# A change to a kernel

A Trainium2 kernel in raw Bass. Each change is traced through the code before it is run; then its result is given, and at the end why.

## The inputs

From the reference program:

~~~python
D_MODEL = 1024
BATCH = 1
SEQ = 512
DEPTH = 1
HEAD_DIM = 64
NA_HEADS = 8
NB_HEADS = 8
NB_KV_HEADS = 2
GRID_W = 64
NA_KH_MAX = 8
NA_KW = 16
WIN = 128
BLOCK = 128
ROPE_THETA = 10000.0
D_FF = 2816
EPS = 1e-6
WIDTH_A = NA_HEADS * HEAD_DIM
WIDTH_BQ = NB_HEADS * HEAD_DIM
WIDTH_BKV = NB_KV_HEADS * HEAD_DIM
D_IN = 3 * WIDTH_A + WIDTH_BQ + 2 * WIDTH_BKV + 2 * D_MODEL
SPLITS = (WIDTH_A, 2 * WIDTH_A, 3 * WIDTH_A,
          3 * WIDTH_A + WIDTH_BQ,
          3 * WIDTH_A + WIDTH_BQ + WIDTH_BKV,
          3 * WIDTH_A + WIDTH_BQ + 2 * WIDTH_BKV,
          3 * WIDTH_A + WIDTH_BQ + 2 * WIDTH_BKV + D_MODEL)
DEPTH_2 = 2
N_MIXERS = 2
CONV_K = 4
M_INNER = 2 * D_MODEL
M_HEADS = 4
M_DV = M_INNER // M_HEADS
M_DK = M_DV // 2
M_CHUNK = 64
R_WIDTH = 3 * D_MODEL // 2
R_BLOCKS = 8
R_BS = R_WIDTH // R_BLOCKS
LRU_C = 8.0
N_A = (DEPTH_2 + 1) // 2
N_B = DEPTH_2 // 2
_drawn_inputs = setup_inputs
def setup_inputs(seed=0):
    out = dict(first_inputs(seed))
    for name, value in second_inputs(seed + 1).items():
        if name != "x":
            out[name + "_2"] = value
    return out
def setup_inputs(seed=0):
    import zlib
    import numpy as np
    out = dict(_drawn_inputs(seed))
    spreads = {}
    factors = {'ffn1_norm': 3.975,
     'mix_norm': 8.0,
     'na_rpb': 5.038,
     'sink_logit': 8.0,
     'ffn2_norm': 4.755,
     'm_conv_b_2': 3.162,
     'm_b_i_2': 64.0,
     'm_skip_2': 3.59,
     'r_b_a_2': 55.734,
     'r_b_x_2': 29.102,
     'm_norm_w_2': 3.101}
    for name, (base, spread) in spreads.items():
        noise = np.random.default_rng([zlib.crc32(name.encode()), seed]).standard_normal(out[name].shape)
        drawn = base * np.exp(spread * noise) if base else spread * noise
        out[name] = __import__('jax').numpy.asarray(drawn.astype(out[name].dtype))
    for name, factor in factors.items():
        out[name] = (out[name] * factor).astype(out[name].dtype)
    return out
~~~

## The kernel

This version passes the check below. Parts that the changes do not touch are left out, as marked.

~~~python
from contextlib import ExitStack, contextmanager
import concourse.bass as bass
from concourse import mybir
F32 = mybir.dt.float32
F32R = mybir.dt.float32r
ACT = mybir.ActivationFunctionType
ALU = mybir.AluOpType
AX_X = mybir.AxisListType.X
P = 128
T = 512
D = 1024
DC = D // P
UB = 8
F_CHUNKS = 22
HD = 64
SCALE = HD ** -0.5
# ... lines 17 to 21 left out
RG_CHUNKS = 12
KEY_COL0 = (0, 8, 24, 32)
# ... lines 24 to 36 stand in the diff
U_HEAD0 = U_GATES + 1
U_PAIR0 = U_HEAD0 + M_HEADS * U_HEAD
U_ROUT = U_PAIR0 + 4 * U_PAIR
U_END = U_ROUT + 2 * DC
U_ALL = U_END + 3
G_FFN = 2 * F_CHUNKS + DC
# ... lines 43 to 48 stand in the diff
G_HEAD0 = G_GATES + 1
G_HEAD = 24
# ... lines 51 to 56 left out
V_SINK = 56
# ... lines 58 to 62 left out
V_ALL = V_PAIR + 4 * V_PER_PAIR
GATE_BLOCKS = [(0, 0), (1, 0), (0, 1), (1, 1), (2, 1), (1, 2), (2, 2)]
class Lin:
    def __init__(self, c, m=0, i=None):
        self.c, self.m, self.i = c, m, i
    def __add__(self, k):
        return Lin(self.c + k, self.m, self.i)
    def v(self, scale=1):
        return self.c * scale if self.i is None else self.i * (self.m * scale) + self.c * scale
    def half(self):
        return Lin(self.c // 2, self.m // 2, self.i)
    @property
    def slot(self):
        assert self.m % 2 == 0
        return self.c % 2
def of_head(i):
    return (lambda c, m: Lin(c, m, i)) if i is not None else (lambda c, m: Lin(c + m * (M_HEADS - 1)))
class Steps:
    def __init__(self, engine, sem):
        self.engine, self.sem, self.at = engine, sem, Lin(0)
    def __call__(self, ins):
        ins.then_inc(self.sem, 1)
        self.at = self.at + 1
    def wait(self):
        self.engine.wait_ge(self.sem, self.at.v())
# ... lines 88 to 94 left out
def build_program(nc, x_in, w_in, vec_in, bias_in, rope_in, maskb_in, ident_in, sel_in, causal_in, out):
    ctx = ExitStack()
    with ctx:
        def sb(name, shape, dt=F32, scope=ctx):
            return scope.enter_context(nc.sbuf_tensor(name, shape, dt))
        def sem(name):
            return ctx.enter_context(nc.semaphore(name))
        x = sb("x", [P, DC, T])
        rstd = sb("rstd", [P, T])
# ... lines 104 to 106 left out
        w_raw = sb("w_raw", [P, 2, UB * P])
        w_hi = sb("w_hi", [P, 2, UB * P], F32R)
        w_lo = sb("w_lo", [P, 2, UB * P], F32R)
        u_hi = sb("u_hi", [P, DC, T], F32R)
        u_lo = sb("u_lo", [P, DC, T], F32R)
        vecs = sb("vecs", [P, V_ALL])
        ones = sb("ones", [P, P])
        ident = sb("ident", [P, P])
        eps = sb("eps", [P, 1])
        with ExitStack() as s:
# ... lines 117 to 122 left out
        with ExitStack() as s:
            ya_hi = sb("ya_hi", [P, 4, T], F32R, s)
# ... lines 125 to 154 stand in the diff
            a_col = sb("a_col", [P, 4, 4], F32, s)
            a_head = sb("a_head", [P, 4], F32, s)
# ... lines 157 to 162 left out
            with ExitStack() as s2:
                g_rows = [sb(f"g_row{k}", [4, T], F32, s2) for k in range(10)]
# ... lines 165 to 173 left out
            pre = sb("pre", [P, 2, T], F32, s)
# ... lines 175 to 178 left out
        with ExitStack() as s:
# ... lines 180 to 189 left out
            decay = sb("decay", [P, 3, T], F32, s)
            tanh = sb("tanh", [P, 3, T], F32, s)
# ... lines 192 to 198 stand in the diff
        tab_loaded = sem("tab_loaded")
        ident_loaded = sem("ident_loaded")
# ... lines 201 to 204 left out
        hi_ready = sem("hi_ready")
        lo_ready = sem("lo_ready")
        unit_used = sem("unit_used")
        bank_read = sem("bank_read")
# ... lines 209 to 223 left out
        v_moved = sem("v_moved")
        cos_ready = sem("cos_ready")
        rotated = sem("rotated")
        bias_loaded = [sem("bias_loaded0"), sem("bias_loaded1")]
        scored = sem("scored")
        biased = sem("biased")
        row_max_ready = sem("row_max_ready")
        exp_ready = sem("exp_ready")
        prob_ready = sem("prob_ready")
        transposed = sem("transposed")
        prob_t_ready = sem("prob_t_ready")
        attended = sem("attended")
        att_hi_ready = sem("att_hi_ready")
        att_lo_ready = sem("att_lo_ready")
        sig_ready = sem("sig_ready")
        merged_ready = sem("merged_ready")
        merged_hi_ready = sem("merged_hi_ready")
        merged_lo_ready = sem("merged_lo_ready")
# ... lines 242 to 289 left out
        out_ready = sem("out_ready")
        stored = sem("stored")
# ... lines 292 to 305 stand in the diff
                sp.dma_start(w_raw[:, k, :], w_in[k]).then_inc(raw_loaded[k], 16)
            with sp.Fori(1, U_ALL // 2) as i:
                for k in range(2):
                    sp.wait_ge(lo_ready, i * 2 + (k - 1))
                    sp.dma_start(w_raw[:, k, :], w_in[bass.ds(i * 2 + k, 1)].rearrange("a p c -> (a p) c"))\
# ... lines 311 to 316 left out
        def _(pe):
            def product(o, pairs, n, last_of_unit=False, start=True, stop=True):
                ins = None
                for k, (b, hi, lo) in enumerate(pairs):
                    wh = w_hi[:, n.slot, b * P:(b + 1) * P]
                    wl = w_lo[:, n.slot, b * P:(b + 1) * P]
                    nc.tensor.matmul(o, wh, hi, start=start and k == 0, stop=False)
                    nc.tensor.matmul(o, wh, lo, start=False, stop=False)
                    ins = nc.tensor.matmul(o, wl, hi, start=False, stop=stop and k == len(pairs) - 1)
                if last_of_unit:
                    ins.then_inc(unit_used, 1)
                return ins
            def unit_ready(n):
                pe.wait_ge(lo_ready, (n + 1).v())
            def bank_free(g):
                pe.wait_ge(bank_read, (g + 1).v())
# ... lines 333 to 348 left out
            def ffn(f, q, nu, u0, g0):
# ... lines 350 to 357 left out
                with pe.Fori(0, DC // 2) as i:
                    for e in range(2):
                        n, g = Lin(u0 + 2 * F_CHUNKS + 3 * e, 6, i), Lin(g0 + 2 * F_CHUNKS + e, 2, i)
                        bank_free(g)
                        for part in range(3):
                            unit_ready(n + part)
                            ks = range(8 * part, min(8 * part + 8, F_CHUNKS))
# ... lines 365 to 374 left out
            for t in range(4):
                ins = nc.tensor.matmul(stat[:, t:t + 1], rstd[0:1, t * P:(t + 1) * P], ones[0:1, 0:1], start=True, stop=True)
            ins.then_inc(rcol_ready, 1)
            for part in range(4):
                n = Lin(U_MIX + 8 + part)
                unit_ready(n)
                for t in range(4):
                    tok = slice(t * P, (t + 1) * P)
                    for c in range(2):
# ... lines 384 to 387 left out
                        ins = nc.tensor.matmul(bank[3 + t][:, :], u_hi[:, k, tok], wl, start=False, stop=k == 7)
                ins.then_inc(unit_used, 1)
# ... lines 390 to 393 left out
            bank_free(g)
            for t in range(4):
                tok = slice(t * P, (t + 1) * P)
                for k in range(8):
                    wh, wl = w_hi[:, n.slot, k * P:(k + 1) * P], w_lo[:, n.slot, k * P:(k + 1) * P]
                    o = bank[g.slot][:, tok]
                    nc.tensor.matmul(o, u_hi[:, k, tok], wh, start=k == 0, stop=False)
                    nc.tensor.matmul(o, u_lo[:, k, tok], wh, start=False, stop=False)
                    ins = nc.tensor.matmul(o, u_hi[:, k, tok], wl, start=False, stop=k == 7)
            ins.then_inc(unit_used, 1)
            pe.wait_ge(bank_read, G_MIX + 14 + 2)
# ... lines 405 to 470 stand in the diff
            norm_stat(4)
            h0, gh0 = Lin(U_HEAD0), Lin(G_HEAD0)
# ... lines 473 to 476 left out
            for t in range(4):
                ins = nc.tensor.matmul(bank[3][:, 4 * t:4 * t + 4], g_rows[5][:, t * P:(t + 1) * P], ident[0:4, 0:4],
                                       start=True, stop=True)
            ins.then_inc(gates_pe, 1)
# ... lines 481 to 491 left out
            def head(i):
# ... lines 493 to 506 left out
                for si in range(4):
                    if si >= 2:
                        pe.wait_ge(sw_ready, of(si - 1, 4).v())
                    for e in range(2):
                        ins = nc.tensor.matmul(bank[3 + si % 2][:, si * P:T], k_m[:, e, si * P:(si + 1) * P],
                                               q_m[:, e, si * P:T], start=e == 0, stop=e == 1)
                    ins.then_inc(s_ready, 1)
                for part in range(2):
                    n = n0 + 9 + part
                    unit_ready(n)
                    for t in range(4):
                        tok = slice(t * P, (t + 1) * P)
                        for c in range(2):
# ... lines 520 to 524 left out
                            ins = nc.tensor.matmul(o, xm_hi[:, k, tok], wl, start=False, stop=k == 3)
# ... lines 526 to 529 left out
                for si in range(4):
                    ins = nc.tensor.matmul(bank[3][:, si * P:T], ones[:, :], sw[:, si, si * P:T], start=si == 0, stop=si == 3)
                ins.then_inc(den_ready, 1)
                for c in range(4):
                    for si in range(4):
                        ins = nc.tensor.matmul(bank[4 + c][:, si * P:T], v_m[:, si, c * P:(c + 1) * P],
# ... lines 536 to 597 left out
        def _(act):
# ... lines 599 to 604 left out
            def split_raw(n):
                act.wait_ge(raw_loaded[n.slot], (n.half() + 1).v(16))
                if n.i is not None or n.c >= 2:
                    act.wait_ge(unit_used, (n + (-1)).v())
                nc.scalar.activation(w_hi[:, n.slot, :], w_raw[:, n.slot, :], ACT.Copy).then_inc(hi_ready, 1)
            def norm_chunk(q, m, nu, gcol):
                act.wait_ge(sq_added, m.v() + 9 * q if m.i is not None else 9 * q + m.c)
                if nu is not None:
                    col = vecs[:, bass.ds(m.v() + gcol, 1)] if m.i is not None else vecs[:, gcol + m.c:gcol + m.c + 1]
                    nc.scalar.activation(at_chunk(u_hi, m), at_chunk(x, m), ACT.Copy, scale=col).then_inc(u_hi_ready, 1)
                nc.scalar.activation(sq[:, m.slot:m.slot + 1, :], at_chunk(x, m), ACT.Square).then_inc(sq_ready, 1)
            def at_chunk(t, m):
                return t[:, bass.ds(m.v(), 1), :] if m.i is not None else t[:, m.c:m.c + 1, :]
            def norm_rms(q):
                act.wait_ge(stat_ready, q + 1)
                nc.scalar.activation(rms[:, :], stat[:, :], ACT.Sqrt, bias=eps[:, 0:1], scale=1.0 / D).then_inc(rms_ready, 1)
            def ffn(f, q, q_next, nu_next, gcol, u0, g0):
                norm_rms(q)
                act.preload_act_table(ACT.Silu)
                with act.Fori(0, F_CHUNKS) as i:
# ... lines 625 to 630 left out
                    nc.scalar.activation(hid_hi[:, bass.ds(i, 1), :], hid[:, :].unsqueeze(1), ACT.Copy).then_inc(hid_hi_ready, 1)
# ... lines 632 to 647 left out
            with act.Fori(0, 4) as i:
                for e in range(2):
                    split_raw(Lin(U_MIX + 2 + e, 2, i))
            for k in range(4):
                split_raw(Lin(U_MIX + 10 + k))
            act.wait_ge(rcol_copied, 1)
            for t in range(4):
                nc.scalar.activation(v_a[:, t, :], bank[3 + t][:, :], ACT.Copy, scale=rstd_col[:, t:t + 1]).then_inc(va_ready, 1)
            for k in range(5):
                split_raw(Lin(U_MIX + 14 + k))
            split_raw(Lin(U_MIX + 19))
            act.wait_ge(bank_read, G_MIX + 13 + 2)
            vb_bank = bank[Lin(G_MIX + 13).slot]
# ... lines 661 to 708 stand in the diff
                    act.wait_ge(bank_read, Lin(G_WOUT0 + e + 3, 2, i).v())
                    norm_chunk(2, Lin(e, 2, i), 2, V_FFN2)
# ... lines 711 to 716 left out
            split_raw(Lin(U_GATES + 2))
            act.wait_ge(f_abs_ready, 1)
            nc.scalar.activation(g_rows[3][:, :], g_rows[2][:, :], ACT.Exp, scale=-1.0).then_inc(gates_act, 1)
            act.wait_ge(gates_act, 1)
            nc.scalar.activation(g_rows[4][:, :], g_rows[3][:, :], ACT.Ln, bias=1.0).then_inc(gates_act, 1)
            def inner_hi(n, g, c):
                split_raw(n + 2)
                act.wait_ge(bank_read, (g + 3).v())
                nc.scalar.activation(xm_hi[:, c, :], xm[:, c, 3:T + 3], ACT.Copy).then_inc(xm_hi_ready, 1)
# ... lines 726 to 733 left out
            nc.scalar.activation(g_rows[9][:, :], g_rows[8][:, :], ACT.Exp, scale=-1.0).then_inc(gates_act, 1)
# ... lines 735 to 738 left out
            def head(i):
                of = of_head(i)
                n0, g0 = of(U_HEAD0, U_HEAD), of(G_HEAD0, G_HEAD)
                def gate_act_of(j, n, g):
                    split_raw(n + 2)
                    act.wait_ge(bank_read, (g + 3).v())
                    dst, f = (o_sig, ACT.Sigmoid) if j < 4 else (z_act, ACT.Silu)
                    nc.scalar.activation(dst[:, j % 4, :], pre[:, j % 2, :], f).then_inc(oz_ready, 1)
                act.wait_ge(unit_used, (n0 + 4).v())
                act.wait_ge(xc_ready, of(4, 4).v())
                for c in range(4):
                    nc.scalar.activation(xy_hi[:, c, :], xc[:, c, :], ACT.Copy).then_inc(xc_hi_ready, 1)
                gate_act_of(0, n0 + 4, g0 + 4)
                gate_act_of(1, n0 + 5, g0 + 5)
                for si in range(4):
                    act.wait_ge(w_arg, of(si + 1, 4).v())
                    nc.scalar.activation(sw[:, si, si * P:T], sw[:, si, si * P:T], ACT.Exp).then_inc(w_exp, 1)
# ... lines 756 to 855 left out
        def _(dve):
# ... lines 857 to 863 left out
            def at_chunk(t, m):
                return t[:, bass.ds(m.v(), 1), :] if m.i is not None else t[:, m.c:m.c + 1, :]
            def split_lo(n):
                dve.wait_ge(hi_ready, (n + 1).v())
                nc.vector.tensor_tensor(w_lo[:, n.slot, :], w_raw[:, n.slot, :], w_hi[:, n.slot, :].bitcast(F32), ALU.subtract)\
                  .then_inc(lo_ready, 1)
            def lo_part(dst, src, hi):
                return nc.vector.tensor_tensor(dst, src, hi.bitcast(F32), ALU.subtract)
            def unit_done(n):
                dve.wait_ge(unit_used, (n + 1).v())
# ... lines 874 to 912 left out
            def convolve(dst, src, w, b, c):
                step(nc.vector.tensor_scalar(dst, src[:, c, 0:T], w(0), b, ALU.mult, ALU.add))
                for j in range(1, 4):
                    step.wait()
                    ins = nc.vector.scalar_tensor_tensor(dst, src[:, c, j:j + T], w(j), dst, ALU.mult, ALU.add)
# ... lines 918 to 927 left out
            for m in range(4):
# ... lines 929 to 932 left out
                nc.vector.tensor_tensor(qk_a[:, m, :].rearrange("p (j r c) -> p j r c", j=4, r=8),
                                        bank[g.slot][:, :].rearrange(by_window, j=4, r=8),
                                        rstd[:, :].rearrange(by_window, j=4, r=8), ALU.mult).then_inc(bank_read, 1)
            with dve.Fori(0, 2) as i:
                for e in range(2):
# ... lines 938 to 940 left out
                    nc.vector.tensor_tensor(qk_a[:, bass.ds(i * 2 + e + 4, 1), :], bank[g.slot][:, :].unsqueeze(1),
                                            rstd[:, :].unsqueeze(1), ALU.mult).then_inc(bank_read, 1)
# ... lines 943 to 947 left out
            for k in range(5):
                n, g = Lin(U_MIX + 12 + k), Lin(G_MIX + 8 + k)
                split_lo(n + 2)
                unit_done(n)
                scaled(unrot[:, :], g).then_inc(bank_read, 1)
                dve.wait_ge(bank_read, (g + 3).v())
                for b in range(4):
                    s0, d0 = 32 * b, 32 * (b ^ 1)
                    step(nc.vector.tensor_tensor(rot_sin[d0:d0 + 32, :], unrot[s0:s0 + 32, :], rope[s0:s0 + 32, 1, :], ALU.mult))
                step.wait()
# ... lines 958 to 1030 stand in the diff
                    split_lo(n + 2)
                    unit_done(n)
                    add_to_x(Lin(e, 2, i), g, 1.0)
# ... lines 1034 to 1036 left out
            for m in range(DC):
                nc.vector.scalar_tensor_tensor(x[:, m, :], x[:, m, :], vecs[:, V_FINAL + m:V_FINAL + m + 1], rstd[:, :],
# ... lines 1039 to 1048 left out
            nc.vector.tensor_tensor(f_row[:, :], gb[32:36, :], rstd[32:36, :], ALU.mult).then_inc(bank_read, 1)
            step.wait()
# ... lines 1051 to 1053 left out
            step.wait()
# ... lines 1055 to 1059 left out
            def inner_lo(of, h, c):
                dve.wait_ge(xm_hi_ready, of(4 * h + c + 1, 4).v())
                lo_part(xm_lo[:, c, :], xm[:, c, 3:T + 3], xm_hi[:, c, :]).then_inc(xm_lo_ready, 1)
# ... lines 1063 to 1075 left out
            step.wait()
            step(nc.vector.tensor_tensor_scan(cum_f[:, :], f_abs[:, :], f_log[:, :], 0.0, ALU.mult, ALU.add))
            step.wait()
# ... lines 1079 to 1287 left out
            def rc_lo_part(c, k3):
                dve.wait_ge(rc_hi_ready, (k3 + (c + 1)).v())
                lo_part(rc_lo[:, c, :], rc[:, c, :], rc_hi[:, c, :]).then_inc(rc_lo_ready, 1)
# ... lines 1291 to 1311 left out
        def _(pool):
            step = Steps(pool, pool_step)
            def norm_sum(q):
# ... lines 1315 to 1317 left out
                for m in range(DC):
                    pool.wait_ge(sq_ready, DC * q + m + 1)
                    pool.wait_ge(sq_added, 9 * q + m + 1)
                    nc.gpsimd.tensor_tensor(sumsq[:, :], sumsq[:, :], sq[:, m % 2, :], ALU.add).then_inc(sq_added, 1)
            norm_sum(0)
            norm_sum(1)
# ... lines 1324 to 1331 stand in the diff
                if k > 0:
                    pool.wait_ge(rotated, k)
                nc.gpsimd.tensor_tensor(rot_cos[:, :], unrot[:, :], rope[:, 0, :], ALU.mult).then_inc(cos_ready, 1)
                if k == 0:
                    pool.wait_ge(va_ready, 4)
                if k < 4:
# ... lines 1338 to 1346 stand in the diff
            pool.dma_start(sel[:, :, :], sel_in).then_inc(sel_loaded, 16)
            pool.dma_start(causal[:, :], causal_in).then_inc(causal_loaded, 16)
            norm_sum(4)
            pool.wait_ge(causal_loaded, 16)
            with pool.Fori(0, M_HEADS) as i, step.turns(i, M_HEADS, 2):
# ... lines 1352 to 1356 left out
                step(nc.gpsimd.tensor_tensor(hsum[:, :], hh[:, 0, :], hh[:, 1, :], ALU.add))
                pool.wait_ge(h_ready, Lin(3, 4, i).v())
                step.wait()
                step(nc.gpsimd.tensor_tensor(hsum[:, :], hsum[:, :], hh[:, 2, :], ALU.add))
                pool.wait_ge(h_ready, Lin(4, 4, i).v())
                step.wait()
                nc.gpsimd.tensor_tensor(hsum[:, :], hsum[:, :], hh[:, 3, :], ALU.add).then_inc(h_summed, 1)
# ... lines 1364 to 1391 left out
def weight_stream(a):
    import numpy as np
    units = []
    def columns(w, c, rows=range(8)):
        units.append(blocks(w, [(r, c) for r in rows]))
    def ffn(gate_w, up_w, down_w):
# ... lines 1398 to 1400 left out
        for c in range(DC):
            for part in range(3):
                columns(down_w, c, range(8 * part, min(8 * part + 8, F_CHUNKS)))
    order = np.concatenate([np.arange(HD * h, HD * (h + 1)) for j in range(4) for h in (j, j + 4)])
    ffn(a["ffn1_w_gate"][0], a["ffn1_w_up"][0], a["ffn1_w_down"][0])
    w = a["w_in"][0]
    for c in range(8):
        columns(w, c)
# ... lines 1409 to 1411 left out
    for c in range(4):
        columns(qb, c)
# ... lines 1414 to 1422 stand in the diff
        columns(a["w_out"][0], c)
    ffn(a["ffn2_w_gate"][0], a["ffn2_w_up"][0], a["ffn2_w_down"][0])
# ... lines 1425 to 1428 left out
    columns(gates, 0)
    for c in range(4):
        columns(w, c)
# ... lines 1432 to 1496 left out
    for kind, j in enumerate((0, 1, 3)):
# ... lines 1498 to 1508 left out
    half = HD // 2
# ... lines 1510 to 1512 left out
    rope = np.stack([np.tile(cos, (4, 1)), np.concatenate([sin, -sin, sin, -sin])], axis=1)
# ... lines 1514 to 1519 left out
    return rope.astype(np.float32), mask, np.eye(P, dtype=np.float32), sel, np.where(k >= q, 1, 0).astype(np.float32)
# ... lines 1521 to 1525 left out
    rope, mask, ident, sel, causal = tables()
# ... lines 1527 to 1539 left out
~~~

## The check

Each version is built for the chip and then run in the instruction-level simulator with its race detector on. The run must end, and the outputs must be finite and agree with the reference within bounds. A version can fail by a data race, a semaphore race, a deadlock, NaN or inf, wrong values, a read of memory that it has not written, or a refusal by the build. The simulator fills memory that was never written with NaN and refuses most reads of bytes that still belong to an earlier tile.

## Change 1, to the kernel above

~~~diff
--- before.py
+++ after.py
@@ -24,13 +24,16 @@
 BIAS_OF = (0, 1, 1, 2)
 U_FFN = 2 * F_CHUNKS + 3 * DC
 U_QKV = 18
-U_MERGE = 3 * DC
+U_GATE = 2 * DC
+U_BRANCH = DC
+U_MERGE = U_GATE + U_BRANCH
 U_WOUT = DC
 U_HEAD = 20
 U_PAIR = 8
 U_FFN1 = 0
 U_MIX = U_FFN1 + U_FFN
 U_MERGE0 = U_MIX + U_QKV
+U_BR0 = U_MERGE0 + U_GATE
 U_WOUT0 = U_MERGE0 + U_MERGE
 U_FFN2 = U_WOUT0 + U_WOUT
 U_GATES = U_FFN2 + U_FFN
@@ -43,6 +46,7 @@
 G_FFN1 = 0
 G_MIX = G_FFN1 + G_FFN
 G_MERGE0 = G_MIX + 14
+G_BR0 = G_MERGE0 + U_GATE
 G_WOUT0 = G_MERGE0 + 4 * DC
 G_FFN2 = G_WOUT0 + DC
 G_GATES = G_FFN2 + G_FFN
@@ -125,30 +129,32 @@
             ya_lo = sb("ya_lo", [P, 4, T], F32R, s)
             yb_hi = sb("yb_hi", [P, 4, T], F32R, s)
             yb_lo = sb("yb_lo", [P, 4, T], F32R, s)
+            gate_a = sb("gate_a", [P, DC, T], F32, s)
+            qk_a = sb("qk_a", [P, DC, T], F32, s)
+            gate_b = qk_a
             with ExitStack() as s2:
-                qk_a = sb("qk_a", [P, 8, T], F32, s2)
-                v_a = sb("v_a", [P, 4, T], F32, s2)
                 v_win = sb("v_win", [P, 4, 2, T], F32, s2)
+                bias = sb("bias", [P, 2, 2, 3 * 256], F32, s2)
                 qk_b = sb("qk_b", [P, 5, T], F32, s2)
                 v_b = sb("v_b", [P, 4, P], F32, s2)
-                bias = sb("bias", [P, 2, 3 * 256], F32, s2)
-                rope = sb("rope", [P, 2, T], F32, s2)
                 mask_b = sb("mask_b", [P, 3 * P], F32, s2)
                 rstd_col = sb("rstd_col", [P, 4], F32, s2)
-                unrot = sb("unrot", [P, T], F32, s2)
-                rot_cos = sb("rot_cos", [P, T], F32, s2)
-                rot_sin = sb("rot_sin", [P, T], F32, s2)
-                score = sb("score", [P, 2, 384], F32, s2)
-                prob = sb("prob", [P, 2, 384], F32, s2)
-                prob_t = sb("prob_t", [P, 2, 384], F32, s2)
                 row = sb("row", [P, 2, 8], F32, s2)
+                with ExitStack() as s3:
+                    rope = sb("rope", [P, 2, T], F32, s3)
+                    unrot = sb("unrot", [P, T], F32, s3)
+                    rot_cos = sb("rot_cos", [P, T], F32, s3)
+                    rot_sin = sb("rot_sin", [P, T], F32, s3)
+                    v_a = sb("v_a", [P, 4, T], F32, s3)
+                with ExitStack() as s3:
+                    prob = sb("prob", [P, 2, 2, 385], F32, s3)
+                    rope_rest = sb("rope_rest", [P, 1020], F32, s3)
+                    prob_t = sb("prob_t", [P, 2, 2, 384], F32, s3)
             with ExitStack() as s2:
                 merged_hi = sb("merged_hi", [P, DC, T], F32R, s2)
                 merged_lo = sb("merged_lo", [P, DC, T], F32R, s2)
-                gate_pre = sb("gate_pre", [P, 2, T], F32, s2)
-                gate_sig = sb("gate_sig", [P, 2, T], F32, s2)
                 branch = sb("branch", [P, 2, T], F32, s2)
-                merged = sb("merged", [P, T], F32, s2)
+                merged = sb("merged", [P, 2, T], F32, s2)
         with ExitStack() as s:
             neg_max = sb("neg_max", [P, M_HEADS, T], F32, s)
             floor = sb("floor", [P, M_HEADS, T], F32, s)
@@ -192,7 +198,8 @@
             pvec = sb("pvec", [P, V_PER_PAIR], F32, s)
             rate = sb("rate", [P, 5, RG_CHUNKS], F32, s)
             pair_rate = sb("pair_rate", [P, 2, 3], F32, s)
-        bank = [ctx.enter_context(nc.psum_tensor(f"bank{k}", [P, T], F32)) for k in range(8)]
+        banks = ctx.enter_context(nc.psum_tensor("banks", [P, 8, T], F32))
+        bank = [banks[:, k, :] for k in range(8)]
         stat = bank[2]
         x_loaded = [sem(f"x_loaded{k}") for k in range(4)]
         vec_loaded = sem("vec_loaded")
@@ -292,14 +299,18 @@
         block = ctx.enter_context(nc.Block())
         def grid(ap, c0, n):
             return ap.rearrange("p (r c) -> p r c", r=8)[:, :, c0:c0 + n]
-        A_TILES = [("a", m, j, e) for m in range(4) for j in range(4) for e in range(2)]
-        B_TILES = [("b", m, n, e) for m in range(4) for n in range(4) for e in range(2)]
-        TILES = A_TILES + B_TILES
+        PAIRS = [(kind, m, j) for kind in ("a", "b") for m in range(4) for j in range(4)]
+        N_PAIRS = len(PAIRS)
         def key_blocks(n):
             return [b for b in (n - 1, n, n + 1) if 0 <= b < 4]
-        def tile_keys(t):
-            kind, m, j, e = TILES[t]
+        def pair_keys(t):
+            kind, m, j = PAIRS[t]
             return 256 if kind == "a" else P * len(key_blocks(j))
+        def prob_cols(t):
+            kind, m, j = PAIRS[t]
+            return slice(0, 256) if kind == "a" else slice(384 - pair_keys(t), 384)
+        def scores_of(t):
+            return banks[:, 4 + 2 * (t % 2):6 + 2 * (t % 2), 0:pair_keys(t)]
         @block.sync
         def _(sp):
             for k in range(2):
@@ -405,66 +416,86 @@
             pe.wait_ge(va_ready, 4)
             pe.wait_ge(rotated, 5)
             pe.wait_ge(ident_loaded, 16)
-            for t in range(len(TILES) + 3):
-                if t < len(TILES):
-                    kind, m, j, e = TILES[t]
-                    half = slice(HD * e, HD * (e + 1))
+            for t in range(N_PAIRS + 2):
+                if t >= 2:
+                    s = t - 2
+                    kind, m, j = PAIRS[s]
+                    nk = pair_keys(s)
+                    pe.wait_ge(prob_ready, s + 1)
+                    if s >= 1:
+                        pe.wait_ge(prob_t_ready, s)
+                    if s == 16:
+                        pe.wait_ge(bank_read, G_MERGE0 + 7 + 3)
+                    for e in range(2):
+                        for b in range(nk // P):
+                            p0 = prob_cols(s).start + b * P
+                            o = bank[2][:, e * 256 + b * P:e * 256 + (b + 1) * P] if kind == "a" else bank[1 + e][:, b * P:(b + 1) * P]
+                            ins = nc.tensor.transpose(o, prob[:, s % 2, e, p0:p0 + P], ident[:, :])
+                    ins.then_inc(transposed, 1)
+                if t < N_PAIRS:
+                    kind, m, j = PAIRS[t]
+                    nk = pair_keys(t)
                     if t >= 2:
                         pe.wait_ge(biased, t - 1)
-                    o = bank[3 + t % 2][:, 0:tile_keys(t)]
-                    if kind == "a":
-                        q_t, k_t = qk_a[half, m, j * P:(j + 1) * P], grid(qk_a[half, 4 + m, :], KEY_COL0[j], 32)
-                    else:
-                        kb = key_blocks(j)
-                        q_t = qk_b[half, m, j * P:(j + 1) * P]
-                        k_t = qk_b[half, 4, kb[0] * P:(kb[-1] + 1) * P]
-                    nc.tensor.matmul(o, q_t, k_t, start=True, stop=True).then_inc(scored, 1)
-                if 2 <= t < len(TILES) + 2:
+                    for e in range(2):
+                        half = slice(HD * e, HD * (e + 1))
+                        if kind == "a":
+                            q_t, k_t = qk_a[half, m, j * P:(j + 1) * P], grid(qk_a[half, 4 + m, :], KEY_COL0[j], 32)
+                        else:
+                            kb = key_blocks(j)
+                            q_t, k_t = qk_b[half, m, j * P:(j + 1) * P], qk_b[half, 4, kb[0] * P:(kb[-1] + 1) * P]
+                        ins = nc.tensor.matmul(bank[4 + 2 * (t % 2) + e][:, 0:nk], q_t, k_t, start=True, stop=True)
+                    ins.then_inc(scored, 1)
+                    u = t // 2
+                    n = Lin(U_MERGE0 + u)
+                    o = bank[u % 2 if u < DC else 0]
+                    if t % 2 == 0:
+                        unit_ready(n)
+                        if u >= 2:
+                            pe.wait_ge(bank_read, G_MERGE0 + (u - 2 if u <= DC else u - 1) + 3)
+                    ks = range(4 * (t % 2), 4 * (t % 2) + 4)
+                    product(o[:, :], [(k, u_hi[:, k, :], u_lo[:, k, :]) for k in ks], n, t % 2 == 1,
+                            start=t % 2 == 0, stop=t % 2 == 1)
+                if t >= 2:
                     s = t - 2
-                    pe.wait_ge(prob_ready, s + 1)
-                    if s >= 2:
-                        pe.wait_ge(prob_t_ready, s - 1)
-                    for b in range(tile_keys(s) // P):
-                        ins = nc.tensor.transpose(bank[5 + s % 2][:, b * P:(b + 1) * P], prob[:, s % 2, b * P:(b + 1) * P],
-                                                  ident[:, :])
-                    ins.then_inc(transposed, 1)
-                if t >= 3:
-                    s = t - 3
-                    kind, m, j, e = TILES[s]
+                    kind, m, j = PAIRS[s]
+                    nb = pair_keys(s) // P
                     pe.wait_ge(prob_t_ready, s + 1)
                     if s == 0:
                         pe.wait_ge(v_moved, 16 * 16)
-                    if e == 0 and s >= 4:
-                        pe.wait_ge(att_lo_ready, s // 2 - 1)
-                    o = bank[(s // 2) % 2][HD * e:HD * (e + 1), 0:P]
-                    nb = tile_keys(s) // P
+                    if s % 4 == 0 and s >= 4:
+                        pe.wait_ge(att_lo_ready, s // 4)
                     for b in range(nb):
-                        if kind == "a":
-                            h = 2 * m + e
-                            v_t = v_win[:, j, b, h * HD:(h + 1) * HD]
-                        else:
-                            v_t = v_b[:, key_blocks(j)[b], e * HD:(e + 1) * HD]
-                        ins = nc.tensor.matmul(o, v_t, prob_t[:, s % 2, b * P:(b + 1) * P], start=b == 0, stop=b == nb - 1)
+                        for e in range(2):
+                            o = bank[3][HD * e:HD * (e + 1), j * P:(j + 1) * P]
+                            if kind == "a":
+                                v_t = v_win[:, j, b, (2 * m + e) * HD:(2 * m + e + 1) * HD]
+                            else:
+                                v_t = v_b[:, key_blocks(j)[b], e * HD:(e + 1) * HD]
+                            ins = nc.tensor.matmul(o, v_t, prob_t[:, s % 2, e, b * P:(b + 1) * P], start=b == 0, stop=b == nb - 1)
                     ins.then_inc(attended, 1)
-            pe.wait_ge(att_lo_ready, len(TILES) // 2)
-            with pe.Fori(0, DC // 2) as i:
-                for e in range(2):
-                    n, g = Lin(U_MERGE0 + 3 * e, 6, i), Lin(G_MERGE0 + 4 * e, 8, i)
-                    for k in range(2):
-                        unit_ready(n + k)
-                        pe.wait_ge(bank_read, (g + (k - 1)).v())
-                        product(bank[k][:, :], [(c, u_hi[:, c, :], u_lo[:, c, :]) for c in range(8)], n + k, True)
-                    unit_ready(n + 2)
-                    pe.wait_ge(bank_read, (g + 1).v())
-                    product(bank[3][:, :], [(k, ya_hi[:, k, :], ya_lo[:, k, :]) for k in range(4)], n + 2)
-                    product(bank[4][:, :], [(4 + k, yb_hi[:, k, :], yb_lo[:, k, :]) for k in range(4)], n + 2, True)
-            pe.wait_ge(merged_lo_ready, DC)
-            with pe.Fori(0, DC // 2) as i:
-                for e in range(2):
-                    n, g = Lin(U_WOUT0 + e, 2, i), Lin(G_WOUT0 + e, 2, i)
-                    unit_ready(n)
-                    bank_free(g)
-                    product(bank[g.slot][:, :], [(k, merged_hi[:, k, :], merged_lo[:, k, :]) for k in range(8)], n, True)
+            pe.wait_ge(att_lo_ready, N_PAIRS // 4)
+            pe.wait_ge(bank_read, G_BR0 + 2)
+            for c in range(DC):
+                n = Lin(U_BR0 + c)
+                unit_ready(n)
+                if c >= 4:
+                    pe.wait_ge(bank_read, G_BR0 + 2 * (c - 4) + 2 + 2)
+                b0 = 2 * (c % 4)
+                product(bank[b0][:, :], [(k, ya_hi[:, k, :], ya_lo[:, k, :]) for k in range(4)], n)
+                product(bank[b0 + 1][:, :], [(4 + k, yb_hi[:, k, :], yb_lo[:, k, :]) for k in range(4)], n, True)
+            n = Lin(U_WOUT0)
+            unit_ready(n)
+            pe.wait_ge(bank_read, G_BR0 + 2 * 4 + 2 + 2)
+            for k in range(DC):
+                pe.wait_ge(merged_lo_ready, k + 1)
+                product(bank[Lin(G_WOUT0).slot][:, :], [(k, merged_hi[:, k, :], merged_lo[:, k, :])], n, k == DC - 1,
+                        start=k == 0, stop=k == DC - 1)
+            for m in range(1, DC):
+                n, g = Lin(U_WOUT0 + m), Lin(G_WOUT0 + m)
+                unit_ready(n)
+                bank_free(g)
+                product(bank[g.slot][:, :], [(k, merged_hi[:, k, :], merged_lo[:, k, :]) for k in range(8)], n, True)
             ffn(1, 2, 2, U_FFN2, G_FFN2)
             norm_stat(3)
             first_unit(Lin(U_GATES), Lin(G_GATES), 3)
@@ -661,48 +692,52 @@
             for t in range(4):
                 ins = nc.scalar.activation(v_b[:, t, :], vb_bank[:, t * P:(t + 1) * P], ACT.Copy, scale=rstd_col[:, t:t + 1])
             ins.then_inc(bank_read, 1)
-            for t in range(len(TILES) + 3):
-                if t < len(TILES):
-                    kind, m, j, e = TILES[t]
-                    nk = tile_keys(t)
-                    act.wait_ge(row_max_ready, t + 1)
-                    if t >= 2:
-                        act.wait_ge(transposed, t - 1)
-                    r = row[:, t % 2, :]
-                    if kind == "b":
-                        h = m + 4 * e
-                        nc.scalar.activation(r[:, 3:4], vecs[:, V_SINK + h:V_SINK + h + 1], ACT.Exp, bias=r[:, 1:2])
-                    nc.scalar.activation(prob[:, t % 2, 0:nk], score[:, t % 2, 0:nk], ACT.Exp, bias=r[:, 1:2],
-                                         accum_out=r[:, 2:3]).then_inc(exp_ready, 1)
-                if 2 <= t < len(TILES) + 2:
+            def attended_hi(q):
+                act.wait_ge(attended, 4 * q + 4)
+                y = ya_hi if q < 4 else yb_hi
+                if q < 4:
+                    dst = y[:, q, :].rearrange("p (r j c) -> p j r c", j=4, r=8)
+                    nc.scalar.activation(dst, bank[3].rearrange("p (j r c) -> p j r c", j=4, r=8), ACT.Copy).then_inc(att_hi_ready, 1)
+                else:
+                    nc.scalar.activation(y[:, q - 4, :], bank[3][:, :], ACT.Copy).then_inc(att_hi_ready, 1)
+            for t in range(N_PAIRS + 2):
+                if t >= 6 and t % 4 == 2:
+                    attended_hi(t // 4 - 1)
+                if t >= 2:
                     s = t - 2
-                    nk = tile_keys(s)
+                    kind = PAIRS[s][0]
+                    nk = pair_keys(s)
                     act.wait_ge(transposed, s + 1)
+                    if s == 0:
+                        act.wait_ge(v_moved, 16 * 16)
                     if s >= 2:
                         act.wait_ge(attended, s - 1)
-                    nc.scalar.activation(prob_t[:, s % 2, 0:nk], bank[5 + s % 2][:, 0:nk], ACT.Copy).then_inc(prob_t_ready, 1)
-                if t >= 3 and (t - 3) % 2 == 1:
-                    s = t - 3
-                    kind, m, j, e = TILES[s]
-                    act.wait_ge(attended, s + 1)
-                    o = bank[(s // 2) % 2][:, 0:P]
-                    if kind == "a":
-                        nc.scalar.activation(grid(ya_hi[:, m, :], 16 * j, 16), o.rearrange("p (r c) -> p r c", r=8), ACT.Copy)\
-                          .then_inc(att_hi_ready, 1)
-                    else:
-                        nc.scalar.activation(yb_hi[:, m, j * P:(j + 1) * P], o, ACT.Copy).then_inc(att_hi_ready, 1)
+                    src = bank[2][:, :].rearrange("p (e k) -> p e k", e=2) if kind == "a" else banks[:, 1:3, 0:nk]
+                    nc.scalar.activation(prob_t[:, s % 2, :, 0:nk], src, ACT.Copy).then_inc(prob_t_ready, 1)
+                if t < N_PAIRS:
+                    kind, m, j = PAIRS[t]
+                    act.wait_ge(row_max_ready, t + 1)
+                    r = row[:, t % 2, :]
+                    cols = slice(0, 256) if kind == "a" else slice(384 - pair_keys(t), 385)
+                    for e in range(2):
+                        p = prob[:, t % 2, e, cols]
+                        ins = nc.scalar.activation(p, p, ACT.Exp, bias=r[:, e:e + 1], accum_out=r[:, 2 + e:3 + e])
+                    ins.then_inc(exp_ready, 1)
+                if t % 2 == 0 and t >= 2:
+                    split_raw(Lin(U_MERGE0 + t // 2 + 1))
+            attended_hi(7)
             act.preload_act_table(ACT.Sigmoid)
-            with act.Fori(0, DC // 2) as i:
-                for e in range(2):
-                    n, g = Lin(U_MERGE0 + 3 * e, 6, i), Lin(G_MERGE0 + 4 * e, 8, i)
-                    for k in range(2):
-                        split_raw(n + k + 2)
-                        act.wait_ge(bank_read, (g + k + 3).v())
-                        nc.scalar.activation(gate_sig[:, k, :], gate_pre[:, k, :], ACT.Sigmoid).then_inc(sig_ready, 1)
-                    split_raw(n + 4)
-                    act.wait_ge(merged_ready, Lin(e + 1, 2, i).v())
-                    nc.scalar.activation(merged_hi[:, bass.ds(i * 2 + e, 1), :], merged[:, :].unsqueeze(1), ACT.Copy)\
-                      .then_inc(merged_hi_ready, 1)
+            def gates_of(c):
+                act.wait_ge(bank_read, G_MERGE0 + DC + c + 3)
+                for pre in (gate_a, gate_b):
+                    nc.scalar.activation(pre[:, c, :], pre[:, c, :], ACT.Sigmoid).then_inc(sig_ready, 1)
+            gates_of(0)
+            for c in range(DC):
+                split_raw(Lin(U_BR0 + 2 + c))
+                if c + 1 < DC:
+                    gates_of(c + 1)
+                act.wait_ge(merged_ready, c + 1)
+                nc.scalar.activation(merged_hi[:, c, :], merged[:, c % 2, :], ACT.Copy).then_inc(merged_hi_ready, 1)
             with act.Fori(0, DC // 2) as i:
                 for e in range(2):
                     split_raw(Lin(U_WOUT0 + 2 + e, 2, i))
@@ -958,73 +993,78 @@
                 dve.wait_ge(cos_ready, k + 1)
                 nc.vector.tensor_tensor(qk_b[:, k, :], rot_cos[:, :], rot_sin[:, :], ALU.add).then_inc(rotated, 1)
             split_lo(Lin(U_MIX + 19))
-            for t in range(len(TILES) + 4):
-                if t < len(TILES):
-                    kind, m, j, e = TILES[t]
-                    nk = tile_keys(t)
-                    h = 2 * m + e if kind == "a" else m + 4 * e
+            def gate_scaled_at(u):
+                unit_done(Lin(U_MERGE0 + u))
+                dst = gate_a[:, u, :] if u < DC else gate_b[:, u - DC, :]
+                nc.vector.tensor_tensor(dst, bank[u % 2 if u < DC else 0][:, :], rstd[:, :], ALU.mult).then_inc(bank_read, 1)
+            def attended_lo(q):
+                dve.wait_ge(att_hi_ready, q + 1)
+                if q < 4:
+                    shape = "p (r j c) -> p j r c"
+                    ins = lo_part(ya_lo[:, q, :].rearrange(shape, j=4, r=8), bank[3].rearrange("p (j r c) -> p j r c", j=4, r=8),
+                                  ya_hi[:, q, :].rearrange(shape, j=4, r=8))
+                else:
+                    ins = lo_part(yb_lo[:, q - 4, :], bank[3][:, :], yb_hi[:, q - 4, :])
+                ins.then_inc(att_lo_ready, 1)
+            for t in range(N_PAIRS + 2):
+                if t % 2 == 0 and 2 <= t <= N_PAIRS:
+                    gate_scaled_at(t // 2 - 1)
+                if 1 <= t < N_PAIRS + 1:
+                    s = t - 1
+                    cols = prob_cols(s)
+                    nk = pair_keys(s)
+                    r = row[:, s % 2, :]
+                    dve.wait_ge(exp_ready, s + 1)
+                    step(nc.vector.reciprocal(r[:, 4:6], r[:, 2:4]))
+                    step.wait()
+                    p = prob[:, s % 2, :, cols]
+                    nc.vector.tensor_tensor(p, p, r[:, 4:6].unsqueeze(2).to_broadcast([P, 2, nk]), ALU.mult).then_inc(prob_ready, 1)
+                if t >= 6 and t % 4 == 2:
+                    attended_lo(t // 4 - 1)
+                if t < N_PAIRS:
+                    kind, m, j = PAIRS[t]
+                    cols = prob_cols(t)
+                    nk = pair_keys(t)
+                    if t >= 2:
+                        dve.wait_ge(transposed, t - 1)
                     dve.wait_ge(scored, t + 1)
-                    if kind == "a" and j == 0:
-                        dve.wait_ge(bias_loaded[h % 2], 16 * (h // 2 + 1))
+                    r = row[:, t % 2, :]
                     if kind == "a":
-                        table = bias[:, h % 2, BIAS_OF[j] * 256:(BIAS_OF[j] + 1) * 256]
+                        if j == 0:
+                            dve.wait_ge(bias_loaded[m % 2], 32 * (m // 2 + 1))
+                        table = bias[:, m % 2, :, BIAS_OF[j] * 256:(BIAS_OF[j] + 1) * 256]
                     else:
                         off = 0 if j > 0 else P
-                        table = mask_b[:, off:off + nk]
-                    r = row[:, t % 2, :]
-                    nc.vector.scalar_tensor_tensor(score[:, t % 2, 0:nk], bank[3 + t % 2][:, 0:nk], SCALE, table,
-                                                   ALU.mult, ALU.add).then_inc(biased, 1)
+                        table = mask_b[:, off:off + nk].unsqueeze(1).to_broadcast([P, 2, nk])
+                        step(nc.vector.tensor_copy(prob[:, t % 2, :, 384:385],
+                                                   vecs[:, V_SINK + m:V_SINK + m + 5:4].unsqueeze(2)))
+                    nc.vector.scalar_tensor_tensor(prob[:, t % 2, :, cols], scores_of(t), SCALE, table, ALU.mult, ALU.add)\
+                        .then_inc(biased, 1)
                     dve.wait_ge(biased, t + 1)
-                    step(nc.vector.reduce_max(r[:, 0:1], score[:, t % 2, 0:nk], AX_X))
-                    step.wait()
-                    if kind == "a":
-                        nc.vector.tensor_scalar(r[:, 1:2], r[:, 0:1], -1.0, None, ALU.mult).then_inc(row_max_ready, 1)
-                    else:
-                        nc.vector.tensor_scalar(r[:, 1:2], r[:, 0:1], vecs[:, V_SINK + h:V_SINK + h + 1], -1.0,
-                                                ALU.max, ALU.mult).then_inc(row_max_ready, 1)
-                if 1 <= t < len(TILES) + 1:
-                    s = t - 1
-                    kind = TILES[s][0]
-                    nk = tile_keys(s)
-                    r = row[:, s % 2, :]
-                    dve.wait_ge(exp_ready, s + 1)
-                    if kind == "a":
-                        step(nc.vector.reciprocal(r[:, 5:6], r[:, 2:3]))
-                    else:
-                        step(nc.vector.tensor_tensor(r[:, 4:5], r[:, 2:3], r[:, 3:4], ALU.add))
+                    if kind == "b":
                         step.wait()
-                        step(nc.vector.reciprocal(r[:, 5:6], r[:, 4:5]))
-                    step.wait()
-                    nc.vector.tensor_scalar(prob[:, s % 2, 0:nk], prob[:, s % 2, 0:nk], r[:, 5:6], None, ALU.mult)\
-                      .then_inc(prob_ready, 1)
-                if t >= 4 and (t - 4) % 2 == 1:
-                    s = t - 4
-                    kind, m, j, e = TILES[s]
-                    dve.wait_ge(att_hi_ready, s // 2 + 1)
-                    o = bank[(s // 2) % 2][:, 0:P]
-                    if kind == "a":
-                        lo_part(grid(ya_lo[:, m, :], 16 * j, 16), o.rearrange("p (r c) -> p r c", r=8),
-                                grid(ya_hi[:, m, :], 16 * j, 16)).then_inc(att_lo_ready, 1)
-                    else:
-                        lo_part(yb_lo[:, m, j * P:(j + 1) * P], o, yb_hi[:, m, j * P:(j + 1) * P]).then_inc(att_lo_ready, 1)
-            with dve.Fori(0, DC // 2) as i:
-                for e in range(2):
-                    n, g = Lin(U_MERGE0 + 3 * e, 6, i), Lin(G_MERGE0 + 4 * e, 8, i)
-                    for k in range(2):
-                        split_lo(n + k + 2)
-                        unit_done(n + k)
-                        nc.vector.tensor_tensor(gate_pre[:, k, :], bank[k][:, :], rstd[:, :], ALU.mult).then_inc(bank_read, 1)
-                    split_lo(n + 4)
-                    unit_done(n + 2)
-                    dve.wait_ge(sig_ready, Lin(2 * e + 2, 4, i).v())
-                    for k in range(2):
-                        nc.vector.tensor_tensor(branch[:, k, :], bank[3 + k][:, :], gate_sig[:, k, :], ALU.mult)\
-                          .then_inc(bank_read, 1)
-                    dve.wait_ge(bank_read, (g + 6).v())
-                    nc.vector.tensor_tensor(merged[:, :], branch[:, 0, :], branch[:, 1, :], ALU.add).then_inc(merged_ready, 1)
-                    dve.wait_ge(merged_hi_ready, Lin(e + 1, 2, i).v())
-                    m = Lin(e, 2, i)
-                    lo_part(at_chunk(merged_lo, m), merged[:, :].unsqueeze(1), at_chunk(merged_hi, m)).then_inc(merged_lo_ready, 1)
+                        cols = slice(cols.start, 385)
+                    nc.vector.tensor_reduce(r[:, 0:2], prob[:, t % 2, :, cols], AX_X, ALU.max, negate=True).then_inc(row_max_ready, 1)
+                    if t % 2 == 1:
+                        split_lo(Lin(U_MERGE0 + t // 2 + 1))
+            split_lo(Lin(U_BR0 + 1))
+            attended_lo(7)
+            def merged_lo_part(c):
+                dve.wait_ge(merged_hi_ready, c + 1)
+                lo_part(merged_lo[:, c, :], merged[:, c % 2, :], merged_hi[:, c, :]).then_inc(merged_lo_ready, 1)
+            for c in range(DC):
+                n = Lin(U_BR0 + c)
+                split_lo(n + 2)
+                unit_done(n)
+                dve.wait_ge(sig_ready, 2 * c + 2)
+                for k, sig in enumerate((gate_a, gate_b)):
+                    nc.vector.tensor_tensor(branch[:, k, :], bank[2 * (c % 4) + k][:, :], sig[:, c, :], ALU.mult)\
+                      .then_inc(bank_read, 1)
+                if c > 0:
+                    merged_lo_part(c - 1)
+                dve.wait_ge(bank_read, G_BR0 + 2 * c + 2 + 2)
+                nc.vector.tensor_tensor(merged[:, c % 2, :], branch[:, 0, :], branch[:, 1, :], ALU.add).then_inc(merged_ready, 1)
+            merged_lo_part(DC - 1)
             with dve.Fori(0, DC // 2) as i:
                 for e in range(2):
                     n, g = Lin(U_WOUT0 + e, 2, i), Lin(G_WOUT0 + e, 2, i)
@@ -1324,8 +1364,8 @@
             pool.wait_ge(stat_ready, 2)
             pool.dma_start(rope[:, :, :], rope_in).then_inc(tab_loaded, 16)
             pool.dma_start(mask_b[:, :], maskb_in).then_inc(tab_loaded, 16)
-            for h in range(2):
-                pool.dma_start(bias[:, h, :], bias_in[h]).then_inc(bias_loaded[h], 16)
+            for h in range(4):
+                pool.dma_start(bias[:, h // 2, h % 2, :], bias_in[h]).then_inc(bias_loaded[h // 2], 16)
             pool.wait_ge(tab_loaded, 32)
             for k in range(5):
                 pool.wait_ge(bank_read, G_MIX + 8 + k + 3)
@@ -1338,9 +1378,9 @@
                     for r in range(4):
                         p0 = (r % 2) * 64 + KEY_COL0[k]
                         pool.dma_start(v_win[32 * r:32 * r + 32, k, :, :], v_a[p0:p0 + 32, r // 2::2, :]).then_inc(v_moved, 16)
-            for h in range(2, 8):
-                pool.wait_ge(biased, 8 * (h // 2))
-                pool.dma_start(bias[:, h % 2, :], bias_in[h]).then_inc(bias_loaded[h % 2], 16)
+            for h in range(4, 8):
+                pool.wait_ge(biased, 4 * (h // 2 - 1))
+                pool.dma_start(bias[:, h // 2 % 2, h % 2, :], bias_in[h]).then_inc(bias_loaded[h // 2 % 2], 16)
             for q in range(2, 4):
                 norm_sum(q)
             pool.wait_ge(stat_ready, 4)
@@ -1414,9 +1454,9 @@
     columns(w, 16)
     columns(w, 17)
     wb = a["w_branch_b"][0][order]
+    for c in range(2 * DC):
+        columns(w, 18 + c)
     for c in range(DC):
-        columns(w, 18 + c)
-        columns(w, 26 + c)
         units.append(np.concatenate([blocks(a["w_branch_a"][0], [(r, c) for r in range(4)])[:, :4 * P],
                                      blocks(wb, [(r, c) for r in range(4)])[:, :4 * P]], axis=1))
     for c in range(DC):
~~~

### Trace

1. Hunks in order.
 - Constants: `U_MERGE` stays 24 units, as 16 gate units then 8 branch units. `G_BR0 = G_MERGE0 + 16`.
 - SBUF: `gate_a` is new, `qk_a` moves outward and doubles as `gate_b`. `bias` doubles. `prob`, `rope_rest` and `prob_t` overlay `rope`, `unrot`, `rot_cos`, `rot_sin` and `v_a`. `merged` gets two slots.
 - PSUM: one `banks` tensor, with `bank[k]` as views of it.
 - Helpers: 64 tiles become 32 pairs.
 - PE: scores in banks 4-7, transposes in bank 2 or banks 1-2, attention in bank 3, gate products in banks 0/1 during attention. Branch and output products are rewritten.
 - ACT: softmax, `prob_t`, `attended_hi`, weight splits inside the loop, sigmoids, `merged_hi`.
 - DVE: gate evacuation, softmax, `attended_lo`, `split_lo` inside the loop, merging.
 - Pool: bias loads in pairs. Host: order of the gate columns.

2. Unit numbers. `U_FFN = 44 + 24 = 68`, so `U_MIX = 68`, `U_MERGE0 = 68 + 18 = 86`, `U_BR0 = 102`, `U_WOUT0 = 110`. The host emits 16 gate columns (18 to 33), then 8 branch units, then the output units. The order matches. Gate c is column 18+c and its partner is 26+c, so `gate_a` takes u<8 and `gate_b` takes u-8. This closes.

3. Gate banks. The evacuation of group g brings `bank_read` to g+3. PE at u=2 waits `G_MERGE0 + 0 + 3`. At u=8 (bank 0, last used by u=6) it waits for group 6, and at u=9 for group 8. Bank 1 is last used by u=7, and B transposes enter it at s=16 behind `pe.wait_ge(bank_read, G_MERGE0 + 7 + 3)`. At entry PE has passed `bank_read, G_MIX + 14 + 2`. This closes.

4. Overlay. `prob` takes 2·2·385·4 = 6160 bytes and `rope_rest` 4080, together 10240. That equals `rope` 4096 plus three times 2048, so `prob_t` (6144) starts on `v_a` (8192). Does anything still read the old bytes? The first `prob` write follows `dve.wait_ge(scored, t + 1)`. `scored` needs PE's `pe.wait_ge(rotated, 5)`, which follows Pool's `cos_ready` and DVE's own sum. The first `prob_t` write follows `act.wait_ge(v_moved, 16 * 16)`, the full count of 16 DMAs. This closes.

5. `gate_b` on `qk_a`. The first `gate_b` write is u=8, at DVE t=18. The last reader of `qk_a` is PE's score of pair 15. Unit 94 is computed by PE at t=16 and 17, after those scores, and `unit_done` waits for it. The Trainium skill states that matmuls complete in program order. This closes.

6. Bias and softmax. m=0 waits for 32 on `bias_loaded[0]`, both DMAs of the slot. The reload for h=4 waits for `biased` 4 and h=6 for 8, which end pairs m=0 and m=1. The sink sits in column 384. `vecs[:, V_SINK + m:V_SINK + m + 5:4]` gives heads m and m+4. The Exp reads it with the scores, so the accumulator includes it. `negate=True` supplies the bias. `prob` reuse waits for `transposed, t - 1`, which covers pair t-2. This closes.

7. ACT's weight splits. Before the loop, `for k in range(5): split_raw(Lin(U_MIX + 14 + k))` covers 82 to 86, and `split_raw(Lin(U_MIX + 19))` covers 87. In the loop, `split_raw(Lin(U_MERGE0 + t // 2 + 1))` at t=2 gives 88, at t=16 gives 95, at t=32 gives 103. The branch loop starts at `U_BR0 + 2 = 104`. Each unit appears once.

8. DVE's weight splits. Before the loop, `split_lo(n + 2)` with n = `U_MIX + 12 + k` covers 82 to 86, and the retained line `split_lo(Lin(U_MIX + 19))` covers 87. That leaves `lo_ready` at 88. In the loop the line is `if t % 2 == 1: split_lo(Lin(U_MERGE0 + t // 2 + 1))`. At t=1, t//2 is 0, so the unit is 87 again. At t=3 it is 88, at t=17 it is 95, at t=31 it is 102. Then `split_lo(Lin(U_BR0 + 1))` gives 103. Is unit 87 really split twice? 68+19 = 87 and 86+0+1 = 87, and both calls run unconditionally. The previous version went on with `split_lo(n + k + 2)` from 88, which agrees that 87 was already done. So DVE makes one split too many.

9. Effect on `w_raw`. SP loads unit n behind `sp.wait_ge(lo_ready, i * 2 + (k - 1))`, that is `lo_ready >= n - 1`. The first split of 87 gives 88, which releases the load of 89 into `w_raw[:, 1, :]`. DVE's second split at t=1 reads that same `w_raw[:, 1, :]`. Its only wait is `hi_ready >= 88`, already met. Nothing orders this read with the DMA's write of unit 89.

10. Effect on `w_lo`. The second split also writes `w_lo[:, 1, :]`. PE uses unit 87 at t=2 and 3 behind `unit_ready`, `lo_ready >= 88`, which the first split already met. No PE wait names 89 there. Could `biased`, `prob_ready` or others order it? At t=2 PE waits `prob_ready, 1` and `biased, 1`. DVE makes `prob_ready` 1 early in its iteration 1, before the repeated split at the end. The product of unit 87 can therefore run against the write. If the DMA has landed, the split also subtracts `w_hi` of 87 from raw data of 89.

11. Later effect. The repeat brings `lo_ready` to 89 before unit 88 is split. SP may then load unit 90 into `w_raw[:, 0, :]` while ACT's `split_raw(88)` at t=2 and DVE's split at t=3 still have to read 88. From there `unit_ready` runs one ahead for every unit, so PE can also read `w_hi` and `w_lo` before they are written. No deadlock follows, because the counter is too high and never too low.

12. Remaining places. Branch banks 2(c%4) and the next are reused at c=4 behind `G_BR0 + 0 + 4`, which is group `G_BR0 + 1` evacuated. `merged` slot c%2 is rewritten after `merged_lo_part(c - 1)`, which is beyond slot c-2's reader. Bank 3 is reused behind `att_lo_ready, s // 4`. All close. On space, the attention phase grows by about 13 KiB, and the sum includes buffers on lines left out, so the total cannot be formed.

13. Weighing. The repeated split of unit 87 is certain on every schedule. Its first consequence is an unordered DVE read of `w_raw[:, 1, :]` against SP's load of unit 89, with the `w_lo` write against PE's read next to it. Wrong weights would follow, but the race detector meets the unordered access first. The forecast is a data race. A small doubt remains over the space sum.

Verdict before the run: it fails with a data race (chance of passing: 4 in 100).

### Result

The version failed with a data race.

~~~text
RaceCondition: Single-core race (core 0)
READ(w_raw) without proper synchronization with prior op WRITE(w_raw) that updates raw_loaded1 to 720, but this READ only waited on raw_loaded1 >= 704. The prior op is SDMA packets on HWDGE queue of SP (qSPDynamicHW) engines 0,1,2,3,4,5,6,7,8,9,10,11,12,13,14,15 (#89 on engine 0).
Prior Instruction I-76 :  SP DMACopy out=[dt.float32@w_raw_set+1024:[[2048, 128], [1, 1024]], R64[SP_bcreg0_lo:SP_bcreg0_hi]] in=[dt.float32@weights_set:R[SP_tmp_74][[1024, 128], [1, 1024]], R64[SP_bcreg0_lo:SP_bcreg0_hi]] queue=qSPDynamicHW mode=Copy oob_is_err=True cce_op=AluOpType.bypass single_packet=False ant_dge_precooked=True  update:S[raw_loaded1]+=16
Current Instruction I-6342 : DVE TensorTensor wait:S[hi_ready]>=88 out=[dt.float32r@w_lo_set+1024:[[2048, 128], [1, 1024]]] in=[dt.float32@w_raw_set+1024:[[2048, 128], [1, 1024]], dt.float32@w_hi_set+1024:[[2048, 128], [1, 1024]]] op=AluOpType.subtract  update:S[lo_ready]++1
~~~

## Trying a fix

Step 8 of the trace found this. I-6342 is the repeated DVE split of unit 87 at t=1, with its met wait `hi_ready` >= 88. It waited on `raw_loaded1` >= 704 only, while the load of unit 89 (I-76) brings it to 720. One of the two splits must go.

~~~diff
--- before.py
+++ after.py
@@ -993,5 +993,4 @@
                 dve.wait_ge(cos_ready, k + 1)
                 nc.vector.tensor_tensor(qk_b[:, k, :], rot_cos[:, :], rot_sin[:, :], ALU.add).then_inc(rotated, 1)
-            split_lo(Lin(U_MIX + 19))
             def gate_scaled_at(u):
                 unit_done(Lin(U_MERGE0 + u))
~~~

DVE now enters the loop with `lo_ready` at 87, and t=1 splits unit 87 once. PE first needs 87 at t=2, after only scores that DVE can serve, so no cycle forms. SP's load of 89 then follows the only read of 87, and t=3 to t=31 give 88 to 102, followed by 103. A second fault hidden in the rewritten phase or the uncounted space remains possible, but the traced waits close. Chance of passing: 85 in 100.

The patched version passed the check.

The run confirms that one split of unit 87 is enough and that the later waits and the space hold; the patched version was not run on a chip. The patch cures the fault. It gives up the split ahead of the loop, so the load of unit 89 is released only at t=1. Skipping the in-loop call at t=1 would also do. "after only scores" is false: PE at t=2 first transposes pair 0, behind `prob_ready` 1. DVE gives that at t=1 before the split of unit 87, so there is still no cycle. "the only read of 87" holds for DVE alone: ACT's `split_raw` reads it too, and `split_lo` waits for that through `hi_ready`.

## Why change 1 failed

The rule comes from the code: each increment of `lo_ready` says both that one more unit is split and that its slot may be loaded again, so each unit has to be split exactly once. Before the change, `split_lo(n + k + 2)` went on from unit 88, and that kept the count exact. A chip would be harmed too: the DMA and DVE run independently, and matmuls could use weights not yet split.

The trace in hindsight. Step 8 decided it, and step 9 named the pair that the detector met. The second hazards, the `w_lo` rewrite against PE in step 10 and the count running one ahead in step 11, come from the same extra call, and the patched version has neither. The doubt over the space sum in steps 12 and 13, which rested on left-out buffers, is settled: the failing version was already built and simulated. The growth recounts to 13312 bytes per partition, which agrees with "about 13 KiB".

To carry over. When a double-buffered stage's calls are moved into another loop, list the unit number of every call on each engine, including the retained calls just before the loop, and check that each unit appears once. A repeated call both reads a slot already released for reloading and shifts every later wait on that counter.
